# A change to a kernel

A Trainium2 kernel in Tile. Each change is traced through the code before it is run; then its result is given, and at the end why.

## The inputs

From the reference program:

~~~python
D_MODEL = 1024
BATCH = 1
SEQ = 1024
DEPTH = 1
HEAD_DIM = 64
RET_W = 3 * D_MODEL // 8
RET_HEADS = RET_W // HEAD_DIM
HGRN_W = 3 * D_MODEL // 8
HGRN_HEADS = HGRN_W // HEAD_DIM
HGRN_DK = HEAD_DIM
GLA_W = D_MODEL // 4
GLA_HEADS = GLA_W // HEAD_DIM
GLA_DK = HEAD_DIM // 2
GLA_QK = GLA_HEADS * GLA_DK
GLA_GATE_RANK = 16
GLA_TAU = 16.0
D_MIX = RET_W + HGRN_W + GLA_W
CHUNK = 64
ROPE_BASE = 10000.0
EPS = 1e-6
F_MIN = 1e-30
N_GROUPS = 4
EXPERTS_PER_GROUP = 8
N_EXPERTS = N_GROUPS * EXPERTS_PER_GROUP
TOP_K_INNER = 2
D_EXPERT = D_MODEL // 4
N_MOD = 6
IN_PROJ_SIZES = (RET_W,) * 4 + (HGRN_W,) * 4 + (GLA_QK, GLA_QK, GLA_W, GLA_W, GLA_GATE_RANK)
IN_PROJ_DIM = sum(IN_PROJ_SIZES)
kernel_name = "hybrid_ret_hgrn2_gla_hmoe_adaln"
~~~

The reference program's inputs, by name, type and shape:

~~~text
x: float32 [1, 1024, 1024]
c: float32 [1, 1024]
positions: int32 [1, 1024]
w_ada: float32 [1, 1024, 6144]
b_ada: float32 [1, 6144]
norm_mix: float32 [1, 1024]
norm_ffn: float32 [1, 1024]
w_in: float32 [1, 1024, 3856]
ret_norm: float32 [1, 384]
hgrn_norm: float32 [1, 384]
hgrn_lb_logits: float32 [1, 384]
gla_wa2: float32 [1, 16, 128]
gla_ba: float32 [1, 128]
gla_norm: float32 [1, 256]
w_out: float32 [1, 1024, 1024]
router_group_w: float32 [1, 1024, 4]
router_group_b: float32 [1, 4]
router_expert_w: float32 [1, 1024, 32]
router_expert_b: float32 [1, 32]
expert_w_gate: float32 [1, 32, 1024, 256]
expert_w_up: float32 [1, 32, 1024, 256]
expert_w_down: float32 [1, 32, 256, 1024]
norm_final: float32 [1024]
~~~

## The kernel

This version passes the check below. Parts that the changes do not touch are left out, as marked.

~~~python
import heapq
from contextlib import ExitStack
import numpy as np
import concourse.bass as bass
import concourse.tile as tile
from concourse import mybir
F32 = mybir.dt.float32
F32R = mybir.dt.float32r
I32 = mybir.dt.int32
U8 = mybir.dt.uint8
U32 = mybir.dt.uint32
AF = mybir.ActivationFunctionType
OP = mybir.AluOpType
AX = mybir.AxisListType.X
PSUM = bass.MemoryType.PSUM
P = 128
S = 1024
D = 1024
KT = D // P
NT = S // P
NE = 32
DE = 256
EPS = 1e-6
RET, HGR, GLA = 384, 384, 256
CAP = 96
STR = S + CAP
TOK0 = 2 * S
LEVELS = (64, 32, 16, 8, 4, 2)
# ... lines 29 to 36 stand in the diff
    f8 = np.float64
    p = np.arange(P)
    t = np.arange(P)
    gam = 1.0 - 2.0 ** (-5.0 - np.arange(6, dtype=f8))
    cols = {}
    cols["ident"] = np.eye(P)
    cols["caus"] = (p[:, None] <= t[None, :]).astype(f8)
    cols["tri"] = (p[:, None] < t[None, :]).astype(f8)
    cols["ones"] = np.ones((P, P))
    hd = (2 * np.arange(3)[None, :] + (p // 64)[:, None])
# ... lines 47 to 53 stand in the diff
    for k, v in cols.items():
        off[k] = (o, v.shape[1])
        o += v.shape[1]
        parts.append(v.astype(np.float32))
    big = np.ascontiguousarray(np.concatenate(parts, 1))
    ms = []
    j = np.arange(64)
    for s in MASKED:
        ms.append((p[:, None] // s) == (2 * (j // s))[None, :])
    ms.append((p[:, None] == t[None, :]) | ((p[:, None] == t[None, :] - 1) & (t[None, :] % 2 == 1)))
    msk = np.ascontiguousarray(np.concatenate(ms, 1).astype(np.float32))
    return off, big, msk
LAT = 0.12
# ... lines 67 to 72 left out
class Sched:
# ... lines 74 to 78 left out
    def add(self, gen, delay=0.0):
# ... lines 80 to 85 left out
    def run(self):
        while self.h:
            when, _, gen, cond = heapq.heappop(self.h)
# ... lines 89 to 91 left out
    def _step(self, gen, cond):
# ... lines 93 to 95 left out
        while True:
# ... lines 97 to 106 left out
            elif y is None:
                self._push(self.end + LAT, gen, None)
            elif isinstance(y, tuple):
# ... lines 110 to 113 left out
    def dep(self, e):
        return self.last + (LAT if self.le is not None and self.le is not e else 0.0)
# ... lines 116 to 125 left out
        e.free = self.last = st + c
# ... lines 127 to 129 left out
    def dma(self, nbytes):
        st = max(self.dma_free, self.last + (LAT if self.le is not None else 0.0))
# ... lines 132 to 138 left out
class Eng:
    def __init__(self, sch, eng, kind, is_psum):
        self.sch, self.eng, self.kind, self.is_psum = sch, eng, kind, is_psum
        self.free = self.busy = 0.0
        self.win = {}
        self.table = None
    def cost(self, name, a, k):
# ... lines 146 to 156 left out
        if kind == "act":
            c = (0.05 if ps else 0.093) + 0.000833 * n
            f = a[2]
            if f not in (AF.Copy, AF.Identity, AF.Square):
                if f != self.table and not (f == AF.Tanh and self.table in (AF.Exp, AF.Sigmoid, AF.Silu)):
                    c += 1.28
                    self.table = f
            c += 0.093 * sum(hasattr(k.get(x), "shape") for x in ("scale", "bias"))
# ... lines 165 to 195 left out
class Res:
    def __init__(self, sch, pool, shape, tag, bufs, dt=F32, tags=None):
        self.sch, self.shape, self.dt = sch, shape, dt
# ... lines 199 to 202 left out
    def donate(self, t):
        self.slots.append((self.sch.end + LAT, None, t))
    def free(self):
        return sum(s[0] <= self.sch.t for s in self.slots)
    def tile(self):
        s = min((s for s in self.slots if s[0] <= self.sch.t), key=lambda s: s[0])
        self.slots.remove(s)
        t = s[2] if s[1] is None else s[1].tile(self.shape, self.dt, name=s[2], tag=s[2], bufs=1)
        self.used[id(t)] = (t, s[1], s[2])
        return t
# ... lines 213 to 216 left out
    def put(self, *ts):
        for t in ts:
            _, pool, tag = self.used.pop(id(t))
            self.slots.append((self.sch.end + LAT, pool, tag))
class Done:
    def __init__(self, sch):
        self.sch, self.d = sch, {}
    def add(self, key, when=None):
        self.d[key] = self.sch.end + LAT if when is None else when
    def __contains__(self, key):
        return key in self.d and self.d[key] <= self.sch.t
def build(tc, A, CB, CM, coff, out):
    nc = tc.nc
    sch = Sched()
    add = sch.add
    def is_psum(x):
        return getattr(x, "space", None) == PSUM
    V = Eng(sch, nc.vector, "dve", is_psum)
    G = Eng(sch, nc.gpsimd, "pool", is_psum)
    T_ = Eng(sch, nc.tensor, "pe", is_psum)
    SC = Eng(sch, nc.scalar, "act", is_psum)
    def dma(dst, src, after=(), **kw):
# ... lines 239 to 241 left out
        r = nc.sync.dma_start(dst, src, **kw)
# ... lines 243 to 246 left out
        sch.ld = r.ins
        at = sch.dma(n)
# ... lines 249 to 251 left out
    def vg(o, a, b, op, bias=0.0):
        n = _size(o)
        d = sch.last + LAT
        tv = max(V.free, d) + 0.068 + 0.00104 * n + bias
        tg = max(G.free, d) + 0.13 + 0.00214 * n
        return tt(V if tv <= tg else G, o, a, b, op)
# ... lines 258 to 261 left out
    def stt(o, a, s, b, op0, op1):
        return V.scalar_tensor_tensor(o, a, s, b, op0=op0, op1=op1)
    def act(o, a, f=AF.Copy, **kw):
        return SC.activation(o, a, f, **kw)
    def mm(o, l, r, start, stop):
        return T_.matmul(o, l, r, start=start, stop=stop, skip_group_check=True)
    def av(o, a):
        n = _size(o)
        ps = is_psum(a)
        d = sch.last + LAT
        ta = max(SC.free, d) + (0.05 if ps else 0.093) + 0.000833 * n
        tv = max(V.free, d) + 0.068 + (0.00104 if ps else 0.00052) * n
        if ta <= tv + ACT_PREF:
# ... lines 275 to 301 left out
    qkp = rpool("qkp")
    rxp = rpool("rxp")
    ps = tc.alloc_tile_pool(name="ps", bufs=1, space=PSUM, reuse_waits="tile")
# ... lines 305 to 307 left out
    msk = cp.tile([P, CM.shape[1]], U8, name="msk")
# ... lines 309 to 320 left out
    mms = Res(sch, ps, [P, 512], "mm", 2)
# ... lines 322 to 324 left out
    t384 = Res(sch, tmpp, [P, 384], "tmp384", 2)
    ohs = Res(sch, mixp, [P, 640], "oh", 2)
    h32s = Res(sch, tmpp, [P, 2, 256], "h32", 1)
    wgs = Res(sch, wp, [P, 2, 2, 384], "wg", W_GRAN, F32R)
    raws = Res(sch, wp, [P, 2, 384], "raw", W_RAW)
    def small(shape, name, dt=F32, bufs=3):
# ... lines 331 to 337 stand in the diff
              (A["hgrn_lb_logits"], 32, 3), (A["gla_ba"], 35, 1), (A["ret_norm"], 36, 3),
              (A["hgrn_norm"], 39, 3), (A["gla_norm"], 42, 2)]
    colv = cp.tile([P, NROW], F32, name="colv")
    cact = cp.tile([P, KT], F32, name="cact")
    posi = mixp.tile([P, NT], I32, name="posi")
    posf = mixp.tile([P, NT], F32, name="posf")
# ... lines 344 to 364 left out
    m0, m1 = cc("m01", 0, 1), cc("m01", 1, 2)
# ... lines 366 to 375 left out
    def sum_sq(dst, src, junk):
        act(junk, src, AF.Square, accum_out=dst)
    def rstd_of(dst, ss, n, width):
        ts(G, dst, ss, 1.0 / n, OP.mult, EPS, OP.add)
        tt(G, dst, dst, epsc[:, 0:1].to_broadcast([P, width]), OP.pow)
# ... lines 381 to 383 left out
    def start_gen():
        slots = [s.rearrange("p (k n) -> p k n", k=KT)
                 for s in (rowv[:, 0:2048], rowv[:, 2048:4096], RX[:, 0:2048], RX[:, 2048:4096])]
        w_at = {}
        def wload(i):
            c = (i % 2) * D + (i // 2) * 256
            src = w_ada[:, c:c + 256].rearrange("(k p) n -> p k n", p=P)
            for h in range(2):
                ks = slice(4 * h, 4 * h + 4)
                w_at[i, h] = dma(slots[i % 4][:, ks], src[:, ks, :])
        p_at = 0.0
        for ap, r0, n in pieces[:3]:
            p_at = dma(rowv[r0:r0 + n, 4096:4224], ap.rearrange("l (r j) -> (l r) j", j=P))
# ... lines 397 to 412 left out
        T_.transpose(prow[:, 0:32], rv_[0:32], ident[0:32, 0:32])
# ... lines 414 to 423 left out
        acc = rowv[:, 4096:6144].rearrange("p (i r n) -> p i r n", i=4, r=2)
        def matvec():
            for i in range(KT):
                sl, pb = slots[i % 4], pab[:, 0]
                pn = PE_K.get(i, 0)
                nv, ac = KT - pn, acc[:, i % 4]
                for k in range(nv):
# ... lines 431 to 435 left out
                    if k < NCH:
                        ts(V, ac[:, r], sl[:, k], cact[:, k:k + 1], OP.mult)
                    else:
                        stt(ac[:, r], sl[:, k], cact[:, k:k + 1], ac[:, r], OP.mult, OP.add)
                at = V.free + LAT
                yield (max(at - 2 * pn * PE_L, w_at[i, 1]),)
                for j in range(2):
                    c, js = 2 * i + j, slice(j * P, (j + 1) * P)
                    for k in range(nv, KT):
                        mm(pb[:, c:c + 1], sl[:, k, js], cact[:, k:k + 1], k == nv, False)
                    if j == 0:
                        sch.last, sch.le = max(sch.last, at - LAT), V
                    for r in range(NCH):
                        mm(pb[:, c:c + 1], ac[:, r, js], ones[:, 0:1], pn == 0 and r == 0, r == NCH - 1)
# ... lines 450 to 454 left out
        for b in range(KT // 2):
            yield lambda: ("pw", 2 * b) in done and ("pw", 2 * b + 1) in done
            s = slice(2 * b, 2 * b + 2)
            ps0, ps1 = [pab[:, 0, 2 * i:2 * i + 2] for i in (2 * b, 2 * b + 1)]
            tt(V, sc1[:, s], ps1, colv[:, 24 + s.start:24 + s.stop], OP.add)
            stt(AB[:, 0, s], sc1[:, s], 1.0, colv[:, 8 + s.start:8 + s.stop], OP.add, OP.mult)
# ... lines 461 to 465 left out
    def trig_gen(pi_at):
        tw = [RX[:, 4352 + i * 256:4352 + (i + 1) * 256].rearrange("p (t f) -> p t f", f=32) for i in range(7)]
        yield (pi_at,)
        V.tensor_copy(posf, posi)
        tt(V, tw[0], posf[:, :, None].to_broadcast([P, NT, 32]),
           cc("invf")[:, None, :].to_broadcast([P, NT, 32]), OP.mult)
        magic = float(1.5 * 2 ** 23)
        yield None
        def split(v, nb):
            outp, r = [], v
            for _ in range(2):
                m = 2.0 ** (np.floor(np.log2(abs(r))) - nb + 1)
                h = np.floor(r / m) * m
                outp.append(float(h))
                r = r - h
            outp.append(float(np.float32(r)))
            return outp
        def reduce(dst, src, period):
            ts(G, tw[5], src, float(1.0 / period), OP.mult, magic, OP.add)
# ... lines 485 to 487 left out
            cur = src
# ... lines 489 to 494 left out
        two_pi = 2.0 * np.pi
        yield from reduce(tw[1], tw[0], two_pi * 1024)
        yield from reduce(tw[2], tw[1], two_pi)
        yield (G.free + LAT,)
        ts(V, tw[3], tw[2], float(np.pi / 2), OP.add)
        ts(V, tw[4], tw[3], float(np.pi), OP.is_gt, float(-two_pi), OP.mult)
# ... lines 501 to 504 left out
        mskf = RX[:, 4352 + 1792:4352 + 1792 + CM.shape[1]]
# ... lines 506 to 510 left out
        V.tensor_copy(msk, mskf)
    def consts_gen():
        yield lambda: ("AB", 3) in done
        for ap, r0, n in pieces[3:]:
            p_at = dma(rowv[r0:r0 + n, 4096:4224], ap.rearrange("l (r j) -> (l r) j", j=P))
        yield (p_at,)
        prow = yield from mss.take()
        T_.transpose(prow[:, 0:NROW - 32], rv_[32:NROW], ident[32:NROW, 32:NROW])
# ... lines 519 to 523 left out
        tt(V, lbw[:, 0], lg_, lg_, OP.subtract)
        act(lbw[:, 1], lbw[:, 0], AF.Exp)
# ... lines 526 to 528 left out
        tt(V, lbw[:, 4], lbw[:, 3], lbw[:, 3], OP.subtract)
# ... lines 530 to 538 left out
        mm(pio[:, 0:P], ones, cc("tri"), True, True)
# ... lines 540 to 548 left out
        dma(br[:, 0:4], A["router_group_b"].to_broadcast([P, 4]))
        dma(br[:, 8:40], A["router_expert_b"].to_broadcast([P, 32]))
        done.add("consts")
    def spread(dst_slot, src_of, scale, bias, key):
        for g in range(4):
            yield from spread_g(g, dst_slot, src_of, scale, bias, key)
    def spread_g(g, dst_slot, src_of, scale, bias, key):
        pt = yield from mss.take()
        pv = pt.rearrange("p (k c) -> p k c", k=2)
        for kk in range(2):
            for j in range(2):
                T_.transpose(pv[:, kk, j * P:(j + 1) * P],
                             src_of(j)[:, (2 * g + kk) * P:(2 * g + kk + 1) * P], ident)
        add(spread_ev(pt, pv, g, dst_slot, scale, bias, key), max(0.0, T_.free - sch.t) + LAT)
        yield None
    def spread_ev(pt, pv, g, dst_slot, scale, bias, key):
# ... lines 565 to 567 left out
        for kk in range(2):
            k = 2 * g + kk
            if bias is None:
                act(h32[:, kk], pv[:, kk], AF.Copy, scale=scale[:, k:k + 1])
            else:
                act(h32[:, kk], pv[:, kk], AF.Identity, scale=scale[:, k:k + 1], bias=bias[:, k:k + 1])
# ... lines 574 to 576 left out
        if key[0] == "h" and key[1] in HVG:
            av(hv, h32)
            vg(HS[dst_slot][:, 1, 2 * g:2 * g + 2], h32, hv.bitcast(F32), OP.subtract, HBIAS)
        else:
            V.tensor_copy(hv, h32)
            tt(V, HS[dst_slot][:, 1, 2 * g:2 * g + 2], h32, hv.bitcast(F32), OP.subtract)
# ... lines 583 to 619 left out
    def first_h():
        rs = small([P, 4], "rsx")
        ssq = small([P, 4], "ssx")
        for gi in range(2):
            js = slice(2 * gi, 2 * gi + 2)
# ... lines 625 to 634 left out
            for t in range(2 * gi, 2 * gi + 2):
                if t in XACT:
                    act(xts[t], xts[t], scale=rs[:, t:t + 1])
# ... lines 638 to 651 left out
    def plan_w(src, c0, n):
        first = len(todo)
        for g in range(4):
            todo.append((src, g, c0, n))
        return first
    def raw_gen():
        while wst["raw"] < len(todo):
            i = wst["raw"]
            src, g, c0, n = todo[i]
            raw = yield from raws.take()
            at = dma(raw[:, :, 0:n],
                     src[2 * g * P:(2 * g + 2) * P, c0:c0 + n].rearrange("(k p) n -> p k n", p=P))
# ... lines 664 to 666 left out
    def split_gen():
        while wst["split"] < len(todo):
# ... lines 669 to 671 left out
            raw, _ = raw_r.pop(i)
            n = todo[i][3]
            av(w[:, 0, :, 0:n], raw[:, :, 0:n])
            add(split_lo(i, w, raw, n), sch.end + LAT - sch.t)
            wst["split"] += 1
            yield None
    def split_lo(i, w, raw, n):
        vg(w[:, 1, :, 0:n], raw[:, :, 0:n], w[:, 0, :, 0:n].bitcast(F32), OP.subtract, LO_BIAS if ("AB", 3) in done else LO_BIAS + SBIAS)
        raws.put(raw)
        w_ready[i] = (w, sch.end + LAT)
# ... lines 682 to 691 left out
    def rel_w(i):
        w, _ = w_ready.pop(i)
# ... lines 694 to 703 left out
    def tok_chunk(first, n, groups, slots, hkey, ev, hook=None):
        for gi_, grp in enumerate(groups):
            acc = {}
            for g in range(4):
                yield from w_wait(first + g)
                for t in grp:
# ... lines 710 to 721 left out
                    for kk in range(2):
                        k = 2 * g + kk
                        for a, (hl, wl) in enumerate(PASSES):
                            mm(p[:, 0:n], HS[slot][:, hl, k, j * P:(j + 1) * P], w[:, wl, kk, 0:n],
# ... lines 726 to 728 left out
                    if g == 3:
                        add(ev(t)(p), T_.free + LAT - sch.t)
                    yield (T_.free - LEAD,)
            if hook:
                hook(gi_)
    def t_chunk(first, nsub, s0, hkeys, ev):
        for sub in range(nsub):
            p = yield from mms.take()
            for g in range(4):
# ... lines 738 to 740 left out
                for kk in range(2):
                    k = 2 * g + kk
                    for a, (wl, hl) in enumerate(PASSES):
                        l, first_, last_ = w[:, wl, kk, sub * P:(sub + 1) * P], k == 0 and a == 0, k == KT - 1 and a == 2
                        if s0:
                            mm(p, l, HT2[:, hl, k].rearrange("p s c -> p (s c)"), first_, last_)
                        else:
                            mm(p[:, 0:256], l, HS[0][:, hl, k], first_, last_)
                            mm(p[:, 256:512], l, HS[1][:, hl, k], False, last_)
                if sub == nsub - 1:
                    rel_w(first + g)
# ... lines 752 to 759 stand in the diff
    RKT = RX[:, 5760:6144].rearrange("p (u t) -> p u t", u=3)
    RPT = RX[:, 6144:6912].rearrange("p (b u t) -> p b u t", b=2, u=3)
    HV = RX[:, 0:2560].rearrange("p (t c) -> p t c", t=4)
# ... lines 763 to 770 stand in the diff
        i = min(range(LVN), key=lambda k: lv_slots[k])
        assert lv_slots[i] <= sch.t
        lv_slots[i] = 1e9
        return i, RX[:, LV0 + i * 640:LV0 + (i + 1) * 640].rearrange("p (u t) -> p u t", u=5)
    OM = {}
    def om(t):
        if t not in OM:
            OM[t] = oms.tile()
        return OM[t]
    def colpos(t):
        return {0: 0, 1: 1, 2: 2, 3: 3, 4: 2, 5: 3, 6: 0, 7: 1}[t] * P
    def ev_rope(t, which):
        def f(p):
            if "trig" not in done:
# ... lines 785 to 789 left out
            pv = p[:, 0:384].rearrange("p (h f) -> p h f", f=32)
            tt(V, dst.rearrange("p (h f) -> p h f", f=32), pv,
               cosT[:, t, None, :].to_broadcast([P, 12, 32]), OP.mult)
            ph = p[:, 0:384].rearrange("p (h two f) -> p h two f", two=2, f=32)
            th = t2.rearrange("p (h two f) -> p h two f", two=2, f=32)
            sb = sinT[:, t, None, :].to_broadcast([P, 6, 32])
            stt(th[:, :, 0, :], ph[:, :, 1, :], -1.0, sb, OP.mult, OP.mult)
# ... lines 797 to 799 left out
            vg(dst, dst, t2, OP.add)
# ... lines 801 to 803 left out
            vg(d3, d3, cc("gk" if which else "gq")[:, :, None].to_broadcast([P, 6, 64]), OP.mult)
# ... lines 805 to 815 left out
    def gate(dst, p, n):
        act(dst, p[:, 0:n], AF.Tanh, scale=0.5)
        yield None
        stt(dst, dst, 1.0, p[:, 0:n], OP.add, OP.mult)
        mput(p)
    def ev_rg(t):
        def f(p):
# ... lines 823 to 826 left out
            vg(om(t)[:, 0:RET], om(t)[:, 0:RET], g, OP.mult)
# ... lines 828 to 831 left out
    def ev_hg(t):
        def f(p):
            o = om(t)[:, RET:RET + HGR]
            if t in hfirst:
# ... lines 836 to 839 left out
                vg(o, o, g, OP.mult)
# ... lines 841 to 857 left out
    def ev_hf(u, half):
        def f(p):
            if "consts" not in done:
                yield lambda: "consts" in done
            act(Ct[:, u], p, AF.Sigmoid)
            act(Kt[:, u], p, AF.Sigmoid, scale=-1.0)
            mput(p)
            yield None
            ts(V, Ct[:, u], Ct[:, u], oml[:, u:u + 1], OP.mult, lbc[:, u:u + 1], OP.add)
            ts(V, Kt[:, u], Kt[:, u], oml[:, u:u + 1], OP.mult)
            done.add(("hf", u, half))
        return f
    def ev_hq(u, half):
        def f(p):
            act(Qt[:, u], p, AF.Sigmoid)
            yield None
            stt(Qt[:, u], Qt[:, u], 0.125, p, OP.mult, OP.mult)
            mput(p)
            done.add(("hq", u, half))
        return f
# ... lines 878 to 884 stand in the diff
            done.add(("gqk", u, half))
            yield 0.0
        return f
# ... lines 888 to 895 stand in the diff
        yield None
        yield lambda: all(("gg", t) in done for t in range(4 * half, 4 * half + 4))
        pg = yield from mss.take()
        for i in range(4):
# ... lines 900 to 906 stand in the diff
        pl = yield from mss.take()
        mm(pl, wa2, gaT, True, True)
        C3 = Ct[:, 3]
        yield None
        r40 = RX[:, 2560:3072]
        ts(V, C3, pl, bag[:, 0:1], OP.add, -40.0, OP.max)
# ... lines 913 to 918 left out
        act(ta, ta, AF.Ln)
        act(tb, tb, AF.Ln, scale=float(2.0 ** 60))
# ... lines 921 to 923 left out
        yield (SC.free + LAT,)
        tt(V, Ct[:, 0:3], ta, tb, OP.add)
        yield None
        for i in range(4):
            c0 = colpos(4 * half + i)
            for u in range(4):
                cu = Ct[:, u, c0:c0 + P]
                V.tensor_tensor_scan(cu, ones, cu, 0.0, OP.mult, OP.add)
            done.add(("cum", 4 * half + i))
            yield (V.free,)
    HO = {}
    prepped, tl, merged = {}, {}, {}
    hp_i = [0]
    def role(ap, s):
        return ap.rearrange("p u (n two s) -> p u n two s", two=2, s=s)
    def hg_items(half):
        items = []
        for t in range(4 * half, 4 * half + 4):
            items += [(t, s) for s in LEVELS] + [(t, "base"), (t, "dec")]
# ... lines 943 to 950 stand in the diff
            t, w = it
            if ("cum", t) not in done:
                yield lambda: ("cum", t) in done
            need = 1 if isinstance(w, int) else 2
            if lv_free() < need:
                yield lambda: lv_free() >= need
            sl = [lv_take() for _ in range(need)]
            add(hg_prep1(it, sl))
            yield (max(SC.free - 0.6, sch.t + 0.2),)
    def hg_prep1(it, sl):
        t, w = it
        c0 = colpos(t)
        cum = Ct[:, :, c0:c0 + P]
        q, k = Qt[:, :, c0:c0 + P], Kt[:, :, c0:c0 + P]
        a = sl[0][1]
# ... lines 966 to 976 stand in the diff
            av_ = a[:, 0:4].rearrange("p u (n two) -> p u n two", two=2)
            cv = cum.rearrange("p u (n two) -> p u n two", two=2)
            G.memset(av_[:, :, :, 0], 0.0)
# ... lines 980 to 1018 stand in the diff
        for it in hg_items(half):
            t, w = it
            if ("prep", it) not in done:
                yield lambda: ("prep", it) in done
            a, b, _ = tl[it]
            if w == "dec":
                yield lambda: ("hi", t) in done and ("gv", t) in done
                if t % 4:
                    yield lambda: ("st", t - 1) in done
                yield lambda: merged.get(t, 0) == 7
                yield from hg_dec(t, a, b, it)
            elif w == "base":
                while lvs.free() < 2:
                    yield lambda: lvs.free() >= 2
                p1, p2 = lvs.tile(), lvs.tile()
                for r in range(2):
                    rr = slice(64 * r, 64 * r + 64)
                    mm(p2[:, r, 0:256], b[rr, 3, :], a[rr, 3:5, :].rearrange("p u t -> p (u t)"), True, True)
                for u in range(3):
                    for r in range(2):
                        rr = slice(64 * r, 64 * r + 64)
                        mm(p1[:, r, u * P:(u + 1) * P], b[rr, u, :], a[rr, u, :], True, True)
                lv_put(it)
                add(hg_merge(it, (p1, p2)), T_.free + LAT - sch.t)
                yield 0.1
            else:
# ... lines 1045 to 1059 stand in the diff
        done.add(("hgdone", half), sch.t)
    def hg_merge(it, pp):
        t, w = it
        if "trig" not in done:
# ... lines 1064 to 1088 stand in the diff
    def hg_dec(t, a, b, it):
        while lvs.free() < 1 or mss.free() < 1:
            yield lambda: lvs.free() >= 1 and mss.free() >= 1
        vt = HV[:, t % 4, :]
        po, pk = lvs.tile(), mss.tile()
        for u in range(4):
            T_.transpose(pk[:, u * P:(u + 1) * P], b[:, u, :], ident)
        tk = T_.free
        o1, o2 = po[:, 0], po[:, 1]
        for u in range(3):
# ... lines 1099 to 1108 stand in the diff
        yield 0.1
    def hg_outp(t, po):
        hb = yield from ohs.take()
        if t in hfirst:
            oh = hb[:, 0:384]
        else:
            hfirst[t] = "out"
# ... lines 1116 to 1121 left out
        add(fin_gen(t), sch.end + LAT - sch.t)
    def hg_state(t, a, pk, it):
        av(HKT, pk)
        mss.put(pk)
        yield None
        vt = HV[:, t % 4, :]
        pu = yield from lvs.take()
# ... lines 1129 to 1135 stand in the diff
        vg(Zh[:, 384:640], Zh[:, 384:640], dl[:, 3:4].to_broadcast([P, 256]), OP.mult)
        lv_put(it)
        yield None
        u3 = pu[:, 0, 0:384].rearrange("p (u c) -> p u c", u=3)
        for r in range(2):
            rr = slice(64 * r, 64 * r + 64)
            tt(V, z3[rr, :, rr], z3[rr, :, rr], u3[rr, :, rr], OP.add)
        for h in range(4):
            rr, c = slice(32 * h, 32 * h + 32), slice(384 + 64 * h, 448 + 64 * h)
            tt(V, Zh[rr, c], Zh[rr, c], pu[rr, 1, 64 * h:64 * h + 64], OP.add)
        lvs.put(pu)
        done.add(("st", t))
    def headnorm(parts, tag):
# ... lines 1149 to 1155 left out
        h0 = 0
        for i, o in enumerate(parts):
            k = o.shape[1] // 64
            V.tensor_reduce(ss[:, h0:h0 + k], sq[:, i, 0:o.shape[1]].rearrange("p (h c) -> p h c", h=k), AX, OP.add)
            h0 += k
# ... lines 1161 to 1164 left out
        h0 = 0
        for o in parts:
            k = o.shape[1] // 64
            o3 = o.rearrange("p (h c) -> p h c", h=k)
            vg(o3, o3, rs[:, h0:h0 + k, None].to_broadcast([P, k, 64]), OP.mult)
            h0 += k
    def ret_gen(half):
        for t in range(4 * half, 4 * half + 4):
# ... lines 1173 to 1180 left out
            for u in range(3):
                T_.transpose(pq[:, u * P:(u + 1) * P], RQK[:, tl_, 0, u * P:(u + 1) * P], ident)
            for u in range(3):
                T_.transpose(pk[:, u * P:(u + 1) * P], RQK[:, tl_, 1, u * P:(u + 1) * P], ident)
# ... lines 1185 to 1191 left out
            for u in range(3):
                for r in range(2):
                    rr = slice(64 * r, 64 * r + 64)
                    mm(pl[:, r, u * P:(u + 1) * P], RKT[rr, u, :], RQT[rr, u, :], True, True)
            yield None
            for r in range(2):
                tt(V, RPT[:, r], pl[:, r, 0:384].rearrange("p (u t) -> p u t", u=3),
                   cc("caus")[:, None, :].to_broadcast([P, 3, P]), OP.mult)
# ... lines 1200 to 1204 left out
            for u in range(3):
                mm(po[:, u * P:(u + 1) * P], RQT[:, u, :], Zr[:, u, :], True, False)
                for r in range(2):
                    c = (2 * u + r) * 64
                    mm(po[:, c:c + 64], RPT[:, r, u, :], RV[:, tl_, c:c + 64], False, True)
            for u in range(3):
                mm(pu[:, u * P:(u + 1) * P], RQK[:, tl_, 1, u * P:(u + 1) * P], RV[:, tl_, u * P:(u + 1) * P],
# ... lines 1212 to 1215 left out
            add(ret_fin(t), sch.end + LAT - sch.t)
            sch.last, sch.le = sch.t, None
            u3 = pu[:, 0:384].rearrange("p (u c) -> p u c", u=3)
            for r in range(2):
                rr = slice(64 * r, 64 * r + 64)
                tt(V, Zr[rr, :, rr], Zr[rr, :, rr], u3[rr, :, rr], OP.add)
            mss.put(pu)
            yield (V.free + LAT,)
            vg(Zr, Zr, cc("gend")[:, :, None].to_broadcast([P, 3, P]), OP.mult)
# ... lines 1225 to 1229 left out
    def fin_gen(t):
# ... lines 1231 to 1234 left out
        vg(gl, gl, og, OP.mult)
        if hfirst[t] == "gate":
            o = om(t)[:, RET:RET + HGR]
            vg(o, o, oh, OP.mult)
# ... lines 1239 to 1249 left out
    def mod_rest():
        for which, c0, ac in (("gf", 5 * D, gate_m), ("gm", 2 * D, gate_m), ("A2", 4 * D, A2), ("B2", 3 * D, B2)):
# ... lines 1252 to 1256 left out
            for k in range(KT + 1):
# ... lines 1258 to 1262 left out
                if k > 0:
                    kk, wt, w_at = cur.pop(0)
                    yield (w_at,)
                    stt(ac, wt, cact[:, kk:kk + 1], ac, OP.mult, OP.add)
                    hs.put(wt)
            yield None
            if which == "A2":
                nfb = yield from hs.take()
                n_at = dma(nfb, A["norm_ffn"].to_broadcast([P, D]))
                yield (n_at,)
            pm = yield from lvs.take()
            for h in range(2):
                mm(pm[:, h, :], ones, ac[:, h * 512:(h + 1) * 512], True, True)
            yield None
            pf = pm.rearrange("p b c -> p (b c)")
            if which == "A2":
                stt(A2, pf, 1.0, nfb, OP.add, OP.mult)
# ... lines 1280 to 1293 left out
    def weights(t, lg, m8):
# ... lines 1295 to 1297 left out
        act(ex[:, 0:4], lg[:, 0:4], AF.Exp, bias=gm[:, 2:3], accum_out=gm[:, 3:4])
        yield lambda: ("top2", t) in done
        tt(G, gm[:, 1:2], m8[:, 1, 1:2], m8[:, 1, 0:1], OP.subtract)
        yield None
        act(ex[:, 4:5], gm[:, 1:2], AF.Exp)
# ... lines 1303 to 1310 left out
    def router(t, lg):
# ... lines 1312 to 1319 left out
        tt(V, ne, iou[:, 0:4], i8[:, 0, 0:1].to_broadcast([P, 4]), OP.not_equal)
# ... lines 1321 to 1323 left out
        stt(em.rearrange("p (g e) -> p g e", g=4), ne[:, :, None].to_broadcast([P, 4, 8]), -3.0e38, e3, OP.mult, OP.add)
# ... lines 1325 to 1330 left out
        tt(V, oh, iou[:, None, :].to_broadcast([P, 2, NE]), i8[:, 1, 0:2, None].to_broadcast([P, 2, NE]), OP.is_equal)
# ... lines 1332 to 1336 left out
        mm(pr[:, 0:NE], ones, msum, True, False)
        mm(pr[:, 0:NE], cc("tri"), mt, False, True)
        tp = T_.free
        tt(G, msum, msum, mt, OP.add)
        done.add(("cnt", t))
        yield (tp + LAT,)
        tmp = yield from t384.take()
        osl = tmp[:, 0:2 * CAP].rearrange("p (j s) -> p j s", j=2)
        rr = tmp[:, 2 * CAP:2 * CAP + 4 * NE].rearrange("p (j c e) -> p j c e", j=2, c=2)
        r3 = tmp[:, 2 * CAP + 4 * NE:2 * CAP + 6 * NE].rearrange("p (j e) -> p j e", j=2)
        sch.last, sch.le = sch.t, None
        tt(V, r3, oh, pr[:, None, 0:NE].to_broadcast([P, 2, NE]), OP.mult)
# ... lines 1349 to 1353 left out
        tt(V, osl, iot[:, None, 0:CAP].to_broadcast([P, 2, CAP]), rk[:, :, None].to_broadcast([P, 2, CAP]), OP.is_equal)
        yield 0.0
        ts(V, rr[:, :, 0], oh, cc("tokm", t, t + 1), OP.mult)
        if ("wts", t) not in done:
            yield lambda: ("wts", t) in done
        tt(V, rr[:, :, 1], oh, wtab[:, t, :, None].to_broadcast([P, 2, NE]), OP.mult)
        yield None
        pl = yield from mss.take()
        for j in range(2):
            mm(pl[0:CAP, 0:2 * NE], osl[:, j], rr[:, j].rearrange("p c e -> p (c e)"), j == 0, j == 1)
# ... lines 1364 to 1370 left out
        ts(G, cd, cd, float(STR), OP.mult)
        tt(G, cd, cd, rk, OP.add)
        rt_n[0] -= 1
    def ffn_gen(t):
# ... lines 1375 to 1381 left out
        add(route_gen(t, rs), sch.end + LAT - sch.t)
        h2 = h2t[t]
        yield None
        for b in range(2):
            c = slice(b * 512, (b + 1) * 512)
            stt(h2[:, c], xt[:, c], rs, A2[:, c], OP.mult, OP.mult)
# ... lines 1388 to 1390 left out
            vg(h2[:, c], h2[:, c], B2[:, c], OP.add)
# ... lines 1392 to 1396 left out
        sch.end = max(sch.end, h_at - 1.0)
        x2r(t)[1].put(h2)
    def route_gen(t, rs):
# ... lines 1400 to 1404 left out
        stt(lg, lg, rs, br, OP.mult, OP.add)
        yield None
        yield from router(t, lg)
    def fold_gen():
        pc = yield from mss.take()
        for j, row in enumerate((A2, B2)):
            for k in range(KT):
                mm(pc[:, 8 * j + k:8 * j + k + 1], row[:, k * P:(k + 1) * P], ident[:, 0:1], True, True)
# ... lines 1413 to 1418 left out
        tt(V, wbv, wr, ab[:, 1, :, None].to_broadcast([P, KT, 40]), OP.mult)
# ... lines 1420 to 1433 left out
    def ev_out(t, i, c0, n):
        def f(p):
# ... lines 1436 to 1463 left out
            p2 = pr.tile()
# ... lines 1465 to 1500 left out
        at = dma(dst, src, after=lds[-DEPTH:][:1] if LI["moe"] and len(lds) >= DEPTH else ())
        lds.append(sch.ld)
        return at
    def e_raw_gen():
        yield lambda: ("lg", 3, 2) in done
        seq = [(e, j) for e in range(NE) for j in range(2)]
        for e, j in LHEAD + [x for x in seq if x not in LHEAD]:
            if j == 0:
# ... lines 1509 to 1511 left out
                for h in range(2):
                    ks = slice(4 * h, 4 * h + 4)
# ... lines 1514 to 1517 left out
            else:
                t = dn_t[e] = yield from dns.take()
                k = slice(EO[e] * DE, (EO[e] + 1) * DE)
                src = w_ed[k, :].rearrange("(p k) n -> p k n", p=P)
# ... lines 1522 to 1524 left out
    def e_split_gen():
# ... lines 1526 to 1532 left out
        for i, (e, g) in enumerate(seq):
# ... lines 1534 to 1541 left out
            if g < 4:
                src = tab[e][:, :, 2 * g:2 * g + 2, :]
                hv, lv = [w[:, h].rearrange("p (g k n) -> p g k n", g=2, k=2) for h in range(2)]
            else:
                src = tab[e][:, g - 4, :]
# ... lines 1547 to 1550 left out
    def e_split_lo(i, e, g, w, src, hv, lv):
# ... lines 1552 to 1554 left out
        tt(G if g in (POOL_G[e % len(POOL_G)] if e else POOL_0) + POOL_E.get(e, ()) else V, lv, src, hv.bitcast(F32), OP.subtract)
        if g == 3:
            gt = gu_t.pop(e)
            _, pool, tag = gus.used[id(gt)]
# ... lines 1559 to 1603 left out
        G.indirect_dma_start(out=x2d, out_offset=bass.IndirectOffsetOnAxis(ap=idx, axis=0),
                             in_=src, in_offset=None, bounds_check=S - 1, oob_is_err=False,
                                 compute_op=OP.add)
# ... lines 1607 to 1764 left out
    def out_fin(t, res, held, p, x, at, nf):
# ... lines 1766 to 1772 left out
        if len(held) == 1:
            cols, p = [slice(0, D)], [held[0].rearrange("p b c -> p (b c)")]
        else:
            cols = [slice(0, 512), slice(512, D)]
        if t not in PREP:
# ... lines 1778 to 1782 left out
            cols, p = [slice(0, D)], [x]
# ... lines 1784 to 1792 left out
        if t >= NT - 1 and len(cols) == 1:
            cols = [slice(0, 512), slice(512, D)]
# ... lines 1795 to 1900 left out
    def more_raws():
        w = yield from wgs.take()
        _, pool, tag = wgs.used.pop(id(w))
# ... lines 1904 to 1992 left out
        py = yield from lvs.take()
# ... lines 1994 to 2024 left out
        sch.t = max([sch.t, sch.dma_free + 2.0] + [e.free for e in engs]) + 1.0
# ... lines 2026 to 2080 left out
        sch.t, sch.dma_free = keep[0], keep[1]
# ... lines 2082 to 2084 left out
        sch.base = sch.end = sch.last = sch.t
        sch.le = None
        act(ctr, ctr, AF.Silu)
        sch.base = sch.end = sch.last = sch.t
        sch.le = None
# ... lines 2090 to 2127 left out
~~~

## The check

Each version is built for the chip and then run in the instruction-level simulator with its race detector on. The run must end, and the outputs must be finite and agree with the reference within bounds. A version can fail by a data race, a semaphore race, a deadlock, NaN or inf, wrong values, a read of memory that it has not written, or a refusal by the build. The simulator fills memory that was never written with NaN and refuses most reads of bytes that still belong to an earlier tile. Tile gives a tile its slot at its first write; tiles of one tag take their slots in the order in which the code first writes them, while other ready work may be reordered; a deadlock over slots is found when the kernel is built.

## Change 1, to the kernel above

~~~diff
--- before.py
+++ after.py
@@ -29,8 +29,7 @@
 MASKED = (16, 8, 4, 2)
 LA_MIN = -64.0
 LV0, LVN = 4352, 4
-QD0 = LV0 + LVN * 640
-RXW = QD0 + 768
+RXW = LV0 + LVN * 640
 W_GRAN, W_RAW = 5, 2
 E_GRAN = 5
 def _consts():
@@ -47,7 +46,7 @@
     cols["gq"] = gam[None, :] ** p[:, None].astype(f8)
     cols["gk"] = gam[None, :] ** (-p[:, None].astype(f8)) * 0.125
     cols["gend"] = gam[hd] ** P
-    cols["m01"] = np.stack([(p // 32) % 2 == 0, (p // 32) % 2 == 1], 1).astype(f8)
+    cols["m01"] = np.stack([(p // 32) % 2 == 0, (p // 32) % 2 == 1], 1) * 32 ** -0.5
     cols["invf"] = np.broadcast_to(10000.0 ** (-np.arange(0, 64, 2) / 64.0), (P, 32))
     cols["tokm"] = np.arange(NT)[None, :] * P + p[:, None] - float(TOK0)
     off, parts, o = {}, [], 0
@@ -331,7 +330,7 @@
         return sm.tile(shape, dt, name=name, tag=name, bufs=bufs)
     done = Done(sch)
     NROW = 44
-    rowv = qkp.tile([P, 6144], F32, name="qkc")
+    rowv = qkp.tile([P, 6656], F32, name="qkc")
     RX = rxp.tile([P, RXW], F32, name="rx")
     rv_ = rowv[0:NROW, 4096:4224]
     pieces = [(A["c"], 0, 8), (A["norm_mix"], 8, 8), (A["b_ada"][:, 0:2 * D], 16, 16),
@@ -752,8 +751,8 @@
                 if g == 3:
                     add(ev(sub)(p), T_.free + LAT - sch.t)
                 yield (T_.free - LEAD,)
-    QK = rowv.rearrange("p (a u t) -> p a u t", a=3, u=4)
-    Qt, Kt, Ct = QK[:, 0], QK[:, 1], QK[:, 2]
+    QK = rowv.rearrange("p (u t) -> p u t", u=13)
+    Kt, Qt, Ct = QK[:, 0:4], QK[:, 4:9], QK[:, 9:13]
     RQK = RX[:, 0:3072].rearrange("p (t w c) -> p t w c", t=4, w=2)
     RV = RX[:, 3072:4608].rearrange("p (t c) -> p t c", t=4)
     RQT = RX[:, 5376:5760].rearrange("p (u t) -> p u t", u=3)
@@ -763,8 +762,6 @@
     HPTm = RX[:, 2560:3840].rearrange("p (h t) -> p h t", h=10)
     HKT = RX[:, 3840:4352]
     lv_slots = [0.0] * LVN
-    QD = [RX[:, QD0 + i * 384:QD0 + (i + 1) * 384].rearrange("p (u r q) -> p u r q", u=3, r=2) for i in range(2)]
-    qd_at, qd_of, qd_n = [0.0, 0.0], {}, [0]
     def lv_free():
         return sum(x <= sch.t for x in lv_slots)
     def lv_take():
@@ -878,7 +875,8 @@
     def ev_gqk(u, half):
         def f(p):
             if u == 0:
-                act(Qt[:, 3], p, AF.Copy, scale=float(32 ** -0.5))
+                act(Qt[:, 3], p, AF.Copy, scale=m0)
+                act(Qt[:, 4], p, AF.Copy, scale=m1)
             else:
                 av(Kt[:, 3], p)
             mput(p)
@@ -888,8 +886,8 @@
     def log_gen(half):
         yield lambda: all(("hf", u, half) in done for u in range(3))
         yield lambda: ("retdone", half) in done
-        ta = RX[:, 4352:4352 + 1536].rearrange("p (u t) -> p u t", u=3)
-        tb = RX[:, 4352 + 1536:4352 + 3072].rearrange("p (u t) -> p u t", u=3)
+        ta = RX[:, 3584:5120].rearrange("p (u t) -> p u t", u=3)
+        tb = RX[:, 5120:6656].rearrange("p (u t) -> p u t", u=3)
         ts(V, ta, Ct[:, 0:3], float(2.0 ** -60), OP.max)
         yield None
         ts(V, tb, Ct[:, 0:3], 1e-30, OP.max, float(2.0 ** -60), OP.min)
@@ -900,7 +898,7 @@
             t = 4 * half + i
             T_.transpose(pg[0:16, colpos(t):colpos(t) + P], GA[t], ident)
         yield None
-        gaT = RX[0:16, 3840:4352]
+        gaT = RX[0:16, 3072:3584]
         act(gaT, pg[0:16, :])
         mss.put(pg)
         yield None
@@ -943,8 +941,6 @@
         return items
     def hg_prep(half):
         yield lambda: ("cum", 4 * half) in done
-        for q_ in QD:
-            G.memset(q_, 0.0)
         yield lambda: ("gqk", 0, half) in done and ("gqk", 1, half) in done
         yield lambda: all(("hq", u, half) in done for u in range(3))
         for it in hg_items(half):
@@ -966,11 +962,13 @@
         b = sl[1][1] if len(sl) > 1 else None
         if w == "dec":
             act(a[:, 0:4], cum, AF.Exp)
-            act(a[:, 4, 0:4], cum[:, :, P - 1], AF.Exp)
+            act(b[:, 4, 0:4], cum[:, :, P - 1], AF.Exp)
+            vg(a[:, 4], q[:, 3], q[:, 4], OP.add)
             vg(b[:, 0:4], cum[:, :, P - 1:P].to_broadcast([P, 4, P]), cum, OP.subtract)
             yield None
             act(b[:, 0:4], b[:, 0:4], AF.Exp)
-            vg(a[:, 0:4], a[:, 0:4], q, OP.mult)
+            vg(a[:, 0:3], a[:, 0:3], q[:, 0:3], OP.mult)
+            vg(a[:, 3], a[:, 3], a[:, 4], OP.mult)
             yield (SC.free + LAT,)
             vg(b[:, 0:4], b[:, 0:4], k, OP.mult)
         elif w == "base":
@@ -980,39 +978,31 @@
             vg(av_[:, :, :, 1], cv[:, :, :, 1], cv[:, :, :, 0], OP.subtract)
             yield None
             act(b[:, 0:4], a[:, 0:4], AF.Exp, scale=-1.0)
+            act(a[:, 4], a[:, 3], AF.Exp)
             act(a[:, 0:4], a[:, 0:4], AF.Exp)
             yield None
             vg(b[:, 0:4], b[:, 0:4], k, OP.mult)
-            stt(a[:, 4], a[:, 3], m1, q[:, 3], OP.mult, OP.mult)
-            stt(a[:, 3], a[:, 3], m0, q[:, 3], OP.mult, OP.mult)
-            vg(a[:, 0:3], a[:, 0:3], q[:, 0:3], OP.mult)
+            vg(a, a, q, OP.mult)
         else:
-            cv, ar = role(cum, w), role(a[:, 0:4], w)
-            mid = cv[:, :, :, 0, w - 1:w].to_broadcast([P, 4, 64 // w, w])
-            vg(ar[:, :, :, 1, :], cv[:, :, :, 1, :], mid, OP.subtract)
-            vg(ar[:, :, :, 0, :], mid, cv[:, :, :, 0, :], OP.subtract)
-            yield None
-            act(a[:, 0:4], a[:, 0:4], AF.Exp)
-            yield None
-            ar, qv, kv = role(a, w), role(q, w), role(k, w)
-            stt(ar[:, 4, :, 1, :], ar[:, 3, :, 1, :], m1, qv[:, 3, :, 1, :], OP.mult, OP.mult)
-            stt(ar[:, 3, :, 1, :], ar[:, 3, :, 1, :], m0, qv[:, 3, :, 1, :], OP.mult, OP.mult)
-            vg(ar[:, 0:4, :, 0, :], ar[:, 0:4, :, 0, :], kv[:, 0:4, :, 0, :], OP.mult)
-            i = qd_n[0] % 2
-            qd_n[0] += 1
-            if qd_at[i] > sch.t:
-                yield lambda: qd_at[i] <= sch.t
-            qd_at[i] = 1e9
-            for r in range(2):
-                rr = slice(64 * r, 64 * r + 64)
-                vg(QD[i][rr, :, r, :].rearrange("p u (n s) -> p u n s", s=w),
-                   ar[rr, 0:3, :, 1, :], qv[rr, 0:3, :, 1, :], OP.mult)
-            qd_of[it] = i
-        tl[it] = (a, b, [s[0] for s in sl])
+            n = 64 // w
+            mid = role(cum, w)[:, :, :, 0, w - 1:w].to_broadcast([P, 4, n, 2 * w])
+            vg(a[:, 0:4].rearrange("p u (n j) -> p u n j", n=n), cum.rearrange("p u (n j) -> p u n j", n=n), mid,
+               OP.subtract)
+            yield None
+            ar = role(a, w)
+            act(ar[:, 0:4, :, 0, :], ar[:, 0:4, :, 0, :], AF.Exp, scale=-1.0)
+            act(ar[:, 4, :, 1, :], ar[:, 3, :, 1, :], AF.Exp)
+            act(ar[:, 0:4, :, 1, :], ar[:, 0:4, :, 1, :], AF.Exp)
+            yield None
+            vg(ar[:, 0:4, :, 0, :], ar[:, 0:4, :, 0, :], role(k, w)[:, :, :, 0, :], OP.mult)
+            vg(ar[:, :, :, 1, :], ar[:, :, :, 1, :], role(q, w)[:, :, :, 1, :], OP.mult)
+        tl[it] = (a, b, sl)
         done.add(("prep", it))
     def lv_put(it):
-        for i in tl[it][2]:
+        for i, _ in tl[it][2]:
             lv_slots[i] = max(T_.free, sch.end) + LAT
+    def hidx(u, r, j=0):
+        return 5 * r + u + j
     def hg_gen(half):
         yield lambda: ("prep", (4 * half, LEVELS[0])) in done
         G.memset(HPTm, 0.0)
@@ -1045,15 +1035,13 @@
                 p1 = yield from lvs.take()
                 m = 64 if w == 64 else P
                 ar = role(a, w)
-                qd = QD[qd_of[it]]
-                for u in range(3):
-                    mm(p1[0:m, 0, u * P:(u + 1) * P], a[:, u, 0:m], qd[:, u].rearrange("p r q -> p (r q)"),
-                       True, True)
                 for r in range(2):
                     rr = slice(64 * r, 64 * r + 64)
-                    gd = p1[0:m, 0, 384:512] if r == 0 else p1[0:m, 1, 0:128]
-                    mm(gd, a[rr, 3, 0:m], ar[rr, 3:5, :, 1, :], True, True)
-                qd_at[qd_of[it]] = T_.free + LAT
+                    mm(p1[0:m, r, 192:320], a[rr, 3, 0:m], ar[rr, 3:5, :, 1, :], True, True)
+                for u in range(3):
+                    for r in range(2):
+                        rr = slice(64 * r, 64 * r + 64)
+                        mm(p1[0:m, r, u * 64:(u + 1) * 64], a[rr, u, 0:m], ar[rr, u, :, 1, :], True, True)
                 lv_put(it)
                 add(hg_merge(it, (p1,)), T_.free + LAT - sch.t)
                 yield 0.1
@@ -1064,25 +1052,25 @@
             yield lambda: "trig" in done
         if w == "base":
             mb = msk[:, 256:384]
-            for src, n, hp in ((pp[1][:, :, 0:256], 2, HPTm[:, 6:10, :].rearrange("p (r v) t -> p r v t", r=2)),
-                               (pp[0][:, :, 0:384], 3, HPTm[:, 0:6, :].rearrange("p (u r) t -> p r u t", r=2))):
-                V.copy_predicated(hp, mb[:, None, None, :].to_broadcast([P, 2, n, P]),
-                                  src.rearrange("p r (h t) -> p r h t", h=n))
+            H = HPTm.rearrange("p (r j) t -> p r j t", r=2)
+            for src, j0, n in ((pp[0], 0, 3), (pp[1], 3, 2)):
+                V.copy_predicated(H[:, :, j0:j0 + n], mb[:, None, None, :].to_broadcast([P, 2, n, P]),
+                                  src[:, :, 0:n * P].rearrange("p r (h t) -> p r h t", h=n))
         else:
-            for h0, n, src in ((0, 8, pp[0][:, 0, :]), (8, 2, pp[0][:, 1, 0:128])):
-                pv = src.rearrange("p (h t) -> p h t", h=n)
-                hp = HPTm[:, h0:h0 + n, :]
-                if w == 64:
-                    act(hp[0:64, :, 64:128], pv[0:64])
-                elif w == 32:
-                    act(hp[0:32, :, 32:64], pv[0:32, :, 0:32])
-                    act(hp[64:96, :, 96:128], pv[64:96, :, 32:64])
-                else:
-                    i = MASKED.index(w)
-                    mk = msk[:, i * 64:(i + 1) * 64].rearrange("p (n s) -> p n s", s=w)
-                    V.copy_predicated(role(hp, w)[:, :, :, 1, :],
-                                      mk[:, None, :, :].to_broadcast([P, n, 64 // w, w]),
-                                      pv.rearrange("p h (n s) -> p h n s", s=w))
+            pv = pp[0][:, :, 0:320].rearrange("p r (h t) -> p r h t", h=5)
+            H = HPTm.rearrange("p (r j) t -> p r j t", r=2)
+            if w == 64:
+                act(H[0:64, :, :, 64:128], pv[0:64])
+            elif w == 32:
+                act(H[0:32, :, :, 32:64], pv[0:32, :, :, 0:32])
+                act(H[64:96, :, :, 96:128], pv[64:96, :, :, 32:64])
+            else:
+                i = MASKED.index(w)
+                mk = msk[:, i * 64:(i + 1) * 64].rearrange("p (n s) -> p n s", s=w)
+                for r in range(2):
+                    V.copy_predicated(role(H[:, r], w)[:, :, :, 1, :],
+                                      mk[:, None, :, :].to_broadcast([P, 5, 64 // w, w]),
+                                      pv[:, r].rearrange("p h (n s) -> p h n s", s=w))
         lvs.put(*pp)
         yield None
         merged[t] = merged.get(t, 0) + 1
@@ -1099,10 +1087,10 @@
             mm(o1[:, u * P:(u + 1) * P], a[:, u, :], Zh[:, u * P:(u + 1) * P], True, False)
             for r in range(2):
                 c = (2 * u + r) * 64
-                mm(o1[:, c:c + 64], HPTm[:, 2 * u + r, :], vt[:, c:c + 64], False, True)
+                mm(o1[:, c:c + 64], HPTm[:, hidx(u, r), :], vt[:, c:c + 64], False, True)
         mm(o2[:, 0:256], a[:, 3, :], Zh[:, 384:640], True, False)
         for h in range(4):
-            mm(o2[:, h * 64:(h + 1) * 64], HPTm[:, 6 + h, :],
+            mm(o2[:, h * 64:(h + 1) * 64], HPTm[:, hidx(3, h // 2, h % 2), :],
                vt[:, 384 + h * 64:448 + h * 64], False, True)
         sch.at(hg_state(t, a, pk, it), tk + LAT)
         sch.at(hg_outp(t, po), T_.free + LAT)
@@ -1129,7 +1117,7 @@
         for u in range(3):
             mm(pu[:, 0, u * P:(u + 1) * P], HKT[:, u * P:(u + 1) * P], vt[:, u * P:(u + 1) * P], True, True)
         mm(pu[:, 1, 0:256], HKT[:, 384:512], vt[:, 384:640], True, True)
-        dl = a[:, 4, 0:4]
+        dl = tl[it][1][:, 4, 0:4]
         z3 = Zh[:, 0:384].rearrange("p (u c) -> p u c", u=3)
         sch.last, sch.le = sch.t, None
         vg(z3, z3, dl[:, 0:3, None].to_broadcast([P, 3, P]), OP.mult)
~~~

### Trace

1. Hunks in order.
- `QD0` removed; `RXW` = 4352 + 4·640 = 6912.
- `m01` carries 32^-0.5 in place of 1.
- `rowv` grows from 6144 to 6656 columns.
- `QK` becomes 13 rows of 512: `Kt` 0:4, `Qt` 4:9, `Ct` 9:13.
- `QD`, `qd_at`, `qd_of` and `qd_n` removed.
- `ev_gqk` writes `Qt[:, 3]` with `m0` and `Qt[:, 4]` with `m1`.
- `ta` 3584:5120, `tb` 5120:6656, `gaT` 3072:3584 of `RX`.
- `QD` memsets removed.
- `hg_prep1`: dec, base and level branches rewritten; `tl` stores `sl`.
- `lv_put` unpacks pairs; `hidx` added.
- Level matmuls: eight, on row tiles `r`, PSUM `p1[:, r]`.
- `hg_merge`: `HPTm` index becomes 5r + j.
- `hg_dec` uses `hidx`; `hg_state` reads `dl` from `b`.

2. Space. `rowv` gains 512 floats (2 KiB) and `RX` loses 768 (3 KiB) per partition, so the total falls. The highest `RX` ends are `RPT` 6912, slot 3 at 6912, `tb` 6656 and `mskf` 6144 + (4·64 + 128) = 6528; all fit. Uses of `RX` in omitted lines cannot be checked.

3. Moved regions of `rowv`. `Kt` is now columns 0:2048, `Qt` 2048:4608, `Ct` 4608:6656. `rv_` (4096:4224) and `acc` (4096:6144) used to alias `Ct`; now `rv_` aliases `Qt[:, 4]`, and `acc` aliases `Qt[:, 4]` and `Ct[:, 0:3]`. Could `ev_gqk` overwrite the staged rows before `consts_gen` transposes them? `ev_gqk` has no printed wait on "consts". `consts_gen` starts at `("AB", 3)`, while `ev_gqk` needs a projection of `h`, which itself depends on `AB` and on many matmuls. The emission order rests on the cost model in omitted lines; the wide gap makes it a low risk.

4. `m0`, `m1` as ScalarE scale. The Trainium skill, "ScalarE: Activation LUTs", says scale may be a per-partition pointer operand, and these are fp32 [128,1] columns in SBUF. Is the factor applied twice? The former `stt` lines with `m0`/`m1` are all removed, and the immediate scale is gone, so once. `Qt[:,3] + Qt[:,4]` = p·32^-0.5 on every partition because the two masks partition p. Both activations come before `mput(p)`, so the PSUM tile is read before release.

5. `log_gen` moves. `gaT` 3072:3584 and `ta` 3584:5120 do not overlap; `r40` is 2560:3072; `HV` is 0:2560. These alias `RV` (3072:4608), `RQT`, `RKT` and `RPT`, all closed by `yield lambda: ("retdone", half) in done`. They also alias `HPTm` (2560:3840). `hg_gen` zeroes `HPTm` only after `("prep", (4*half, 64))`, which follows `("cum", ...)`, emitted after the last read of `ta`, `tb` and `gaT`. For half 1, retention's `RV` has already reused those bytes before `retdone`. `GA[t]` is defined in omitted lines; an overlap with 3584:4352 cannot be tested.

6. Dec branch. `a[:,4]` = q3+q4 is written in full, and `a[:,3]` = exp(cum3)·a4. The decay moves to `b[:, 4, 0:4]`; dec has `need = 2`, so `b` exists. `hg_dec` transposes only `b[:, 0:4]`. `dl` is read by the two `vg` on `Zh` before `lv_put(it)`, which frees both slots.

7. Base branch. ScalarE order: `b` = exp(-a), `a[:,4]` = exp(a3), then `a[:,0:4]` exp in place. The read of raw `a[:,3]` is emitted before the overwrite, and Tile orders the write-after-read on the shared tile. `vg(a, a, q)` has shapes [P,5,128] on both sides. Values match the old `stt` pair.

8. Level values. With w = 64, n = 1: `mid` broadcasts [P,4,1,1] to [P,4,1,128]. With w = 2, n = 32: [P,4,32,4], three free dims. The even half holds cum − mid, and `scale=-1.0` gives exp(mid − cum); the odd half gives exp(cum − mid). Both equal the old values. The last `vg` is [P,5,n,w] against `role(q, w)`, now five rows. The even half of `a[:,4]` is never written, and it is not read: lhsT uses `a[rr, u≤3]` and rhs uses `ar[rr, 3:5, :, 1, :]`.

9. Removed `QD` block. It carried the `qd_at` wait and two memsets; both protected only `QD`. Prep now has one fewer stall, and slot reuse is still gated by `lv_free`.

10. Level matmuls and banks. From `pm[:, h, :]` with 512 columns, an `lvs` tile is two banks, index `r`. Row tile 0 (partitions 0:64) writes only `p1[:, 0]`, row tile 1 only `p1[:, 1]`. The Trainium skill, "PSUM — Partial Sum Buffer", warns that writes from different row tiles into one bank collide; here they never share one within the item. Every matmul has start and stop true on disjoint columns 192:320, 0:64, 64:128, 128:192, so cleared bits lose no sum. Columns 0:320 are all written for partitions 0:m. For w = 64 the merge reads `pv[0:64]` only. The rhs [64,2,n,w] flattens to 128 and [64,n,w] to 64, matching the outputs.

11. Index map. Bank r holds j = 0..2 for HGRN head 2u+r and j = 3, 4 for the GLA masks m0, m1 within partitions 64r.., that is GLA head 2r + (j−3). `H[:, r, j]` is row 5r + j. `hidx(u, r)` = 5r + u agrees. `hidx(3, h//2, h%2)` gives 3, 4, 8, 9 for h = 0..3, which agrees with head 2r + j'. Base: `pp[0]` = p1 (n = 3, j0 = 0, 384 columns), `pp[1]` = p2 (n = 2, j0 = 3, 256 columns); consistent.

12. Merge operands. Base `copy_predicated`: [P,2,n,128], three free dims. Masked levels, per r: [P,5,n,w], with one PSUM input and all operands starting at partition 0. ScalarE copies for w = 64 and 32: source [m,2,5,64], spanning two banks with step 512 then 64; destination [m,2,5,·]. The Trainium skill, "Advanced Engine Details and Errata", states that trn2 can read several PSUM banks in one instruction. Three free dims on ScalarE also occur in the activations of step 8; the skill gives only a general 4-D operand layout, so a refusal is unlikely but not excluded. For w = 32, keys 0:32 pair with odd block 0 (columns 0:32 → tokens 32:64), and keys 64:96 with columns 32:64 → tokens 96:128; correct.

13. Weighing. Values, indices and banks trace consistently, and no unwritten byte is read in the printed lines. Residual risks, in order of meeting: a build refusal of a new four-dimensional access pattern, then aliasing changed by altered emission timing (steps 3 and 5). The riskiest new access is the alternating row-tile matmul into `p1`, closed by the bank index in `mm(p1[0:m, r, u * 64:(u + 1) * 64], ...)`. The forecast is a pass.

Verdict before the run: it passes the check (chance of passing: 80 in 100).

### Result

The version passed the check.

## Why change 1 passed

A near version failed with a data race:

~~~text
PsumBankConflict: PSUM bank conflict (core 0): PE WRITE(lv1_1993) and the earlier PE WRITE(lv1_1993) both use PSUM bank 6, partitions 0-31, and nothing orders them: the earlier instruction is PE instruction #1063 and engine PE is only synchronized with PE instructions through #1034. PSUM collision: two Tensor Engine matmuls from different row tiles (stationary operands at SBUF partitions 0 and 32, tiling mode 32x64) write the same PSUM bank quadrant (partitions 0-63 and 0-63) without ordering. The PE array runs different row tiles of one tiling mode concurrently; on trn2 this is NRT error 1004 (PSUM_COLLISION) at 4 or more fp32 columns per matmul and silently wrong sums at 1-2 columns.
[cut]
~~~

From that version to this one (the hunks that bear on the fault; 9 others are left out):

~~~diff
--- before.py
+++ after.py
@@ -47,5 +47,5 @@
     cols["gk"] = gam[None, :] ** (-p[:, None].astype(f8)) * 0.125
     cols["gend"] = gam[hd] ** P
-    cols["m01"] = np.stack([(p // 32) % 2 == 0, (p // 32) % 2 == 1], 1).astype(f8)
+    cols["m01"] = np.stack([(p // 32) % 2 == 0, (p // 32) % 2 == 1], 1) * 32 ** -0.5
     cols["invf"] = np.broadcast_to(10000.0 ** (-np.arange(0, 64, 2) / 64.0), (P, 32))
     cols["tokm"] = np.arange(NT)[None, :] * P + p[:, None] - float(TOK0)
@@ -877,5 +876,6 @@
         def f(p):
             if u == 0:
-                act(Qt[:, 3], p, AF.Copy, scale=float(32 ** -0.5))
+                act(Qt[:, 3], p, AF.Copy, scale=m0)
+                act(Qt[:, 4], p, AF.Copy, scale=m1)
             else:
                 av(Kt[:, 3], p)
@@ -997,9 +1002,4 @@
         for i, _ in tl[it][2]:
             lv_slots[i] = max(T_.free, sch.end) + LAT
-    def heads():
-        for u, j in ((3, 0), (0, 0), (3, 1), (1, 0), (2, 0)):
-            for r in range(2):
-                k0, n = (64 * r + 32 * j, 32) if u == 3 else (64 * r, 64)
-                yield r, u, slice(k0, k0 + n), j
     def hidx(u, r, j=0):
         return 5 * r + u + j
@@ -1032,7 +1036,11 @@
                 m = 64 if w == 64 else P
                 ar = role(a, w)
-                for r, u, ks, j in heads():
-                    c = (u + j) * 64
-                    mm(p1[0:m, r, c:c + 64], a[ks, u, 0:m], ar[ks, u, :, 1, :], True, True)
+                for r in range(2):
+                    rr = slice(64 * r, 64 * r + 64)
+                    mm(p1[0:m, r, 192:320], a[rr, 3, 0:m], ar[rr, 3:5, :, 1, :], True, True)
+                for u in range(3):
+                    for r in range(2):
+                        rr = slice(64 * r, 64 * r + 64)
+                        mm(p1[0:m, r, u * 64:(u + 1) * 64], a[rr, u, 0:m], ar[rr, u, :, 1, :], True, True)
                 lv_put(it)
                 add(hg_merge(it, (p1,)), T_.free + LAT - sch.t)
~~~

The weakest place is the level matmul block. With `QD` removed, the HGRN matmuls, as the GLA ones did before, run on two row tiles that write one `lvs` tile. The Trainium skill, "PSUM — Partial Sum Buffer", states the rule, and the message agrees with it: different row tiles may not write one bank at once.

Every stationary slice is `rr = slice(64 * r, 64 * r + 64)` and every output is `p1[0:m, r, ...]`, so the row tile at partition 0 uses only bank `r = 0` and the one at partition 64 only bank `r = 1`.

The near version split the GLA heads by partition: `heads()` gave `k0, n = (64 * r + 32 * j, 32)`. For `r = 0`, `j = 0` and `j = 1` start at partitions 0 and 32, yet both write `p1[0:m, 0]`, at columns 192:256 and 256:320. That matches "stationary operands at SBUF partitions 0 and 32, tiling mode 32x64". Output partitions 0-63 point to `w == 64`. The message names no lines, so this pair is likely.

This version separates the heads by data: `Qt[:, 3]` and `Qt[:, 4]` carry `m0` and `m1`, and one 64-row matmul with rhs `ar[rr, 3:5, :, 1, :]` fills 192:320. The chip is not run.

The trace in hindsight. Step 10 decided it: each 64-row tile writes only its own bank `r`, and the near version's conflict confirms that this was the real risk. One detail of step 12 is false: it gives the ScalarE source as [m,2,5,64] for both `w = 64` and `w = 32`, but at `w = 32` each of the two copies reads [32,2,5,32]; the outcome does not depend on it. Steps 2, 3 and 5 rested on left-out lines: other uses of `RX`, the emission order of `ev_gqk` against `consts_gen`, and the place of `GA[t]`. Step 10 inferred the two-bank `lvs` tile from `pm[:, h, :]`. The pass settles, for the build and the simulator, the four-dimensional operands doubted in step 12 and the aliasing doubted in steps 3 and 5.

To carry over. When a change splits a matmul's contraction into partition slices, list each slice's start partition against the PSUM bank it writes: two different row tiles of one tiling mode must not write the same PSUM bank quadrant with nothing to order them, even on disjoint columns. Heads narrower than the slice can be separated by masking the moving operand, as `m0` and `m1` do here.
